# A change to a kernel

A Trainium2 kernel in raw Bass. Each change is traced through the code before it is run; then its result is given, and at the end why.

## The inputs

From the reference program:

~~~python
D_MODEL = 1024
BATCH = 1
SEQ = 512
DEPTH = 2
RW_HEADS = 8
RW_HEAD_DIM = 64
RW_W = RW_HEADS * RW_HEAD_DIM
DECAY_LORA = 64
ICLR_LORA = 64
GATE_LORA = 128
LNX_EPS = 64e-5
RW_COLS = 3 * RW_W + DECAY_LORA + ICLR_LORA + GATE_LORA
POOL_GROUPS = 4
POOL_W = 512
POOL_GW = POOL_W // POOL_GROUPS
POOL_WINDOWS = (2, 4, 8, 16)
POOL_MAXW = 16
CONV_W = 512
CONV_K = 3
ATT_HQ = 8
ATT_HKV = 2
ATT_G = ATT_HQ // ATT_HKV
ATT_HD = 64
ATT_WINDOW = 128
ATT_BLOCK = 128
ROPE_THETA = 10000.0
ATT_COLS = (ATT_HQ + 2 * ATT_HKV) * ATT_HD
N_BRANCH = 4
GATE_COLS = N_BRANCH * D_MODEL
IN_COLS = RW_COLS + POOL_W + 3 * CONV_W + ATT_COLS + GATE_COLS
IN_SPLITS = (RW_COLS, RW_COLS + POOL_W, RW_COLS + POOL_W + 3 * CONV_W, RW_COLS + POOL_W + 3 * CONV_W + ATT_COLS)
D_FF = ((8 * D_MODEL // 3 + 255) // 256) * 256
NORM_EPS = 1e-6
kernel_name = 'hybrid_gated_parallel_block'
~~~

The reference program's inputs, by name, type and shape:

~~~text
x: float32 [1, 512, 1024]
positions: int32 [1, 512]
norm1_g: float32 [2, 1024]
w_in: float32 [2, 1024, 8704]
shift_mu: float32 [2, 1792]
w_decay_up: float32 [2, 64, 512]
w0: float32 [2, 512]
a_up: float32 [2, 64, 512]
a0: float32 [2, 512]
g_up: float32 [2, 128, 512]
k_k: float32 [2, 512]
k_a: float32 [2, 512]
r_k: float32 [2, 8, 64]
lnx_g: float32 [2, 512]
lnx_b: float32 [2, 512]
w_rwkv_out: float32 [2, 512, 1024]
pool_w: float32 [2, 4, 128, 128]
pool_scale: float32 [2, 512]
w_pool_out: float32 [2, 512, 1024]
conv_w: float32 [2, 3, 512]
w_conv_out: float32 [2, 512, 1024]
q_norm_g: float32 [2, 64]
k_norm_g: float32 [2, 64]
sinks: float32 [2, 8]
w_attn_out: float32 [2, 512, 1024]
w_o: float32 [2, 1024, 1024]
norm2_g: float32 [2, 1024]
w_ffn_gate: float32 [2, 1024, 2816]
w_ffn_up: float32 [2, 1024, 2816]
w_ffn_down: float32 [2, 2816, 1024]
~~~

## The kernel

This version passes the check below. Parts that the changes do not touch are left out, as marked.

~~~python
from contextlib import ExitStack
import math
import concourse.bass as bass
from concourse import mybir
F32 = mybir.dt.float32
F32R = mybir.dt.float32r
I32 = mybir.dt.int32
U8 = mybir.dt.uint8
ACT = mybir.ActivationFunctionType
ALU = mybir.AluOpType
AX = mybir.AxisListType.X
LAYERS = 2
SEQ = 512
D_MODEL = 1024
KT = D_MODEL // 128
RW_W = 512
IN_COLS = 8704
IN_TILES = IN_COLS // 128
# ... lines 19 to 21 left out
GATE_T0 = ATT_T0 + 768 // 128
# ... lines 23 to 27 left out
D_FF = 2816
FT = D_FF // 128
# ... lines 30 to 32 left out
MASKED = -1e30
# ... lines 34 to 58 stand in the diff
_c = 0
# ... lines 60 to 78 left out
MASK_COLS = _c
# ... lines 80 to 85 stand in the diff
        def place(name, shape, dt, offset=None):
            size = mybir.dt.size(dt)
            for n in shape[1:]:
                size *= n
            if offset is None:
                offset = at[0]
                at[0] += (size + 63) // 64 * 64
# ... lines 93 to 98 stand in the diff
        cosT = place("cosT", [128, SEQ], F32)
        sinT = place("sinT", [128, SEQ], F32)
        raw = place("raw", [128, RING, CB * 128], F32)
        w_hi = place("w_hi", [128, RING, CB * 128], F32R)
        w_lo = place("w_lo", [128, RING, CB * 128], F32R)
        h_hi = place("h_hi", [128, KT, SEQ], F32R)
        h_lo = place("h_lo", [128, KT, SEQ], F32R)
        mixed = place("mixed", [128, KT, SEQ], F32)
# ... lines 107 to 110 left out
        one_minus_ka = place("one_minus_ka", [128, 4], F32)
# ... lines 112 to 119 stand in the diff
        mx_hi = place("mx_hi", [128, KT, SEQ], F32R, U + 16 * KB)
# ... lines 121 to 125 left out
        acc = [ctx.enter_context(nc.psum_tensor(f"acc{i}", [128, 512], F32)) for i in range(ACCS)]
        aux = [ctx.enter_context(nc.psum_tensor(f"aux{i}", [128, 512], F32)) for i in range(4)]
        def con(name, w=None):
            c = CON[name]
            return consts[:, c:c + (w or 128)]
        def msk(name, i=0, w=128):
            c = MSK[name] + i * w
            return masks[:, c:c + w]
# ... lines 134 to 141 left out
        def R(i, n=512):
            return workR[:, :, :].rearrange("p s n -> p (s n)")[:, i * 512:i * 512 + n]
        def sems(names):
            made = {n: ctx.enter_context(nc.semaphore(n)) for n in names.split()}
            nums = [s.num for s in made.values()]
            assert max(nums) - min(nums) == len(nums) - 1
# ... lines 148 to 154 stand in the diff
            "st_A st_R st_B st_K st_V st_G st_bonus "
            "cs_ready y_full y_hi_ready y_ready pool_raw pool_mm qraw_ready qsq_ready qssq_done qvar_ready "
            "qroot_ready qn_ready rot_done qk_ready v_turned v_ready vpad_ready "
            "scores_done scores_read negmax_ready exp_done probs_ready turned pt_a pt_v pv_done yd_hi_ready yd_ready "
# ... lines 159 to 165 stand in the diff
            def __init__(self, eng, sem):
                self.eng, self.sem, self.n = eng, sem, 0
# ... lines 168 to 250 left out
        def blocks_pe(pe, bank, first, rhs, chunk0, slot0=0, ready=None):
# ... lines 252 to 264 left out
        h_rhs = [(h_hi[:, k, :], h_lo[:, k, :]) for k in range(KT)]
        def group_pe(pe, tile, bank0, chunk0, slot0, rhs, free):
            if free:
                pe.wait_ge(L["acc_free"], tile - ACCS + 1)
            blocks_pe(pe, acc[bank0], 0, h_rhs, chunk0, slot0)
            if free:
                pe.wait_ge(L["acc_free"], tile - ACCS + 2)
# ... lines 272 to 274 left out
            act.wait_ge(L["acc_free"], tile - 2)
# ... lines 276 to 281 left out
            dve.tensor_tensor(out if first else tmp, sg, acc[bank0 + 1][:, :], ALU.mult).then_inc(L["acc_free"], 2)
            if not first:
                dve.wait_ge(L["acc_free"], tile + 2)
                dve.tensor_tensor(out, out, tmp, ALU.add).then_inc(L["mixed_ready"], 1)
        def branch_loop(eng, n0, tile0, chunk0, what, rhs=None, sg=None, tmp=None):
            with eng.Fori(0, 2) as it:
                for g in range(4):
                    tile = it * 8 + (tile0 + 2 * g)
                    chunk = it * (4 * C_GROUP) + (chunk0 + C_GROUP * g)
                    slot0 = (C_GROUP * g) % RING
                    bank0 = 2 * g % ACCS
                    n = it * 4 + (n0 + g + 1)
                    if what == "pe":
                        group_pe(eng, tile, bank0, chunk, slot0, rhs, True)
                    if what == "act":
                        if g >= 0:
                            group_act(eng, n, tile, bank0, chunk + 2, sg[g % 2])
                    if what == "dve":
                        out = mixed[:, bass.ds(it * 4 + g, 1), :].rearrange("p a n -> p (a n)")
                        group_dve(eng, n, tile, bank0, chunk + 3, sg[g % 2], tmp, out, False)
        def load_chunks(sp, layer, c0, c1):
            stream = w_dram.rearrange("l c p n -> (l c) p n")
            def load(c, s, rel):
                if rel is not None:
                    sp.wait_ge(L["split_ready"], rel)
                sp.dma_start(raw[:, s, :], stream[bass.ds(layer * CHUNKS + c, 1)].rearrange("a p n -> (a p) n"))\
                    .then_inc(L[f"raw{s}"], 16)
            if c0 == 0:
# ... lines 310 to 315 stand in the diff
        def split_chunks(pool, c0, c1):
            def split(s, loaded, free, done):
                pool.wait_ge(L[f"raw{s}"], loaded)
                if free is not None:
                    pool.wait_ge(L["chunk_done"], free)
                pool.tensor_tensor(w_hi[:, s, :], raw[:, s, :], con("ones", 1).broadcast_to([128, CB * 128]), ALU.mult).then_inc(L["split_hi"], 1)
                pool.wait_ge(L["split_hi"], done)
                pool.tensor_tensor(w_lo[:, s, :], raw[:, s, :], w_hi[:, s, :].bitcast(F32), ALU.subtract)\
                    .then_inc(L["split_ready"], 1)
            if c0 == 0:
                for s in range(RING):
                    split(s, 16, None, s + 1)
                c0 = RING
            with pool.Fori(c0 // RING, c1 // RING) as r:
                for s in range(RING):
                    split(s, r * 16 + 16, r * RING + (s - RING + 1), r * RING + (s + 1))
        with nc.Fori(0, LAYERS) as layer:
            with nc.Block() as block:
# ... lines 334 to 355 left out
                @block.sync
# ... lines 357 to 366 stand in the diff
                    def proj(tile, ready=None):
                        if tile >= ACCS:
                            pe.wait_ge(L["acc_free"], tile - ACCS + 1)
# ... lines 370 to 438 left out
                    for b in range(TT):
                        mm = pe.transpose(aux[0][:, b * 128:b * 128 + 128], qraw[5 % 3][:, b * 128:b * 128 + 128],
                                          con("eye"))
# ... lines 442 to 448 stand in the diff
                    pe.wait_ge(L["y_ready"], 8)
                    for n in range(8):
# ... lines 451 to 475 left out
                        for pr in range(2):
                            for tj in range(2):
                                for blk in range(2):
                                    src = pr * 512 + tj * 256 + blk * 128
                                    mm = pe.matmul(aux[0][64 * pr:64 * pr + 64, tj * 128:tj * 128 + 128],
# ... lines 481 to 489 stand in the diff
                    def done(tile):
                        act.wait_ge(L["chunk_done"], last_chunk(tile))
# ... lines 492 to 530 left out
                        act.activation(kkn_, kkn_, ACT.Sqrt).then_inc(L["kk_root"], 1)
# ... lines 532 to 538 stand in the diff
                        act.activation(Cs, acc[(T_CONV + 3 * j) % ACCS][:, :], ACT.Copy).then_inc(L["cs_ready"], 1)
# ... lines 540 to 567 left out
                    for n in range(8):
# ... lines 569 to 579 left out
# ... lines 580 to 589 stand in the diff
                def _(dve):
# ... lines 591 to 599 left out
                        dve.wait_ge(L["chunk_done"], last_chunk(tile))
# ... lines 601 to 608 left out
                    for j in range(4):
# ... lines 610 to 645 left out
# ... lines 646 to 653 stand in the diff
# ... lines 654 to 732 left out
                    def mix_in(n):
                        t = T_MIX + 2 * n
                        group_dve(dve, n + 1, t, t % ACCS, last_chunk(t + 1), sgA[n % 2], tmpA, mixed[:, n % 8, :],
                                  n < 8)
                    sinks = params[:, COL["sinks"]:COL["sinks"] + 8].rearrange("p (j q) -> p q j", q=2)
                    for n in range(8):
# ... lines 739 to 766 left out
# ... lines 767 to 777 stand in the diff
                    dve.memset(state[:, 0], 0.0)
            with nc.Fori(0, TT) as tt:
                with nc.Block() as block:
# ... lines 781 to 786 left out
                    blk = lambda i: R(i, 1024).rearrange("p (j g c n) -> p j g c n", j=4, g=2, c=2)
# ... lines 788 to 800 stand in the diff
                            sp.dma_start(out, scratch[a][bass.ds(tt, 1)].rearrange("a p j n -> (a p) j n"))\
                                .then_inc(S[name], 16)
                        load(SA, AR[:, :, 0, :], "in_AR")
                        load(SR, AR[:, :, 1, :], "in_AR")
# ... lines 805 to 814 stand in the diff
                        pool.wait_ge(S["zeroed"], 6)
                        pool.wait_ge(S["tokB_ready"], 1)
                        for c in range(2):
                            pool.tensor_copy(Bblk[rows(c), :, :, c, :], Btok[rows(c)]).then_inc(S["blk_ready"], 1)
# ... lines 819 to 824 stand in the diff
                                pool.tensor_copy(nMTblk[rows(c), :, g, c, :], nMA[rows(c), g, :, 64:128])\
# ... lines 826 to 831 stand in the diff
                            for j in range(4):
                                mm = pe.transpose(bank4(aux[i])[:, j, :], src[:, j, :], con("eye"))
                            mm.then_inc(S["turned4"], 1)
                        free = ("tokA_ready", "tokB_ready", "tokK_ready", "tokV_ready")
                        def gram(src, sem, done):
                            for g in range(2):
                                for i in range(2):
                                    b = 2 * g + i
                                    done(b)
                                    for j in range(2 * i, 2 * i + 2):
                                        mm = pe.matmul(aux[b][:, (j % 2) * 256:(j % 2) * 256 + 256], src[rows(g), j, :],
                                                       AR[rows(g), j, :, :].rearrange("p w t -> p (w t)"),
# ... lines 844 to 901 stand in the diff
                                pe.matmul(bank4(aux[2])[rows(g), j, :], Ktok[:, j, g, :],
# ... lines 903 to 906 left out
                        def advance(c, bank):
# ... lines 908 to 911 left out
                            mm.then_inc(S["s_mm"], 1)
# ... lines 913 to 918 stand in the diff
                            for j in range(4):
                                out = bank4(aux[3])[rows(g), j, :]
                                pe.matmul(out, Vtok[:, j, g, :], GK[:, g, j, 1, :], start=True, stop=False)
# ... lines 922 to 936 stand in the diff
# ... lines 937 to 939 left out
# ... lines 940 to 948 stand in the diff
                        act.wait_ge(S["y_mm"], 1)
                        act.activation(yv.rearrange("p j t -> p (j t)"), aux[3][:, :], ACT.Copy).then_inc(S["y_read"], 1)
                        act.wait_ge(S["yvar"], 1)
# ... lines 952 to 957 stand in the diff
# ... lines 958 to 964 left out
                        def gram(out, sem, b):
                            g, i = divmod(b, 2)
                            dve.wait_ge(S[sem], b + 1)
# ... lines 968 to 1005 stand in the diff
# ... lines 1006 to 1009 left out
                        for c in range(2):
# ... lines 1011 to 1014 left out
# ... lines 1015 to 1021 stand in the diff
                            .then_inc(S["yc_ready"], 1)
# ... lines 1023 to 1032 stand in the diff
                        step(dve.tensor_tensor(yv, yv, bonus, ALU.add))
                        dve.tensor_tensor(yv, yv, gf, ALU.mult).then_inc(S["yout_ready"], 1)
# ... lines 1035 to 1053 stand in the diff
                        blocks_pe(pe, acc[m % ACCS], 0, [(mx_hi[:, k, :], mx_lo[:, k, :]) for k in range(KT)],
# ... lines 1055 to 1062 left out
                    for m in range(KT):
                        pe.wait_ge(L["acc_free"], T_DOWN + m - ACCS + 1)
                        first = m * FT
                        blocks_pe(pe, acc[m % ACCS], first, [(hid_hi[:, k, :], hid_lo[:, k, :]) for k in range(FT)],
# ... lines 1067 to 1076 stand in the diff
                    act.wait_ge(L["h2"], KT)
                    with act.Fori(0, FT // 2) as it:
# ... lines 1079 to 1082 left out
                        for i in range(2):
                            act.wait_ge(L["hid_full"], it * 2 + (i + 1))
                            act.activation(hid_hi[:, bass.ds(it * 2 + i, 1), :].rearrange("p a n -> p (a n)"), tC[i],
                                           ACT.Copy).then_inc(L["hid_hi_ready"], 1)
# ... lines 1087 to 1097 stand in the diff
                            .then_inc(L["acc_free"], 1)
                    dve.wait_ge(L["acc_free"], T_FFN)
# ... lines 1100 to 1103 left out
                            dve.tensor_tensor(tC[i], sgC[i], acc[2 * i][:, :], ALU.mult).then_inc(L["acc_free"], 1)
# ... lines 1105 to 1127 left out
    L = w.shape[0]
    return w.reshape(L, rows, 128, cols, 128).transpose(0, 3, 1, 2, 4)
def weight_stream(inp):
    import numpy as np
    w_in = tile_blocks(inp["w_in"], KT, IN_TILES)
    order = [12, 13] + [i for j in range(4) for i in (j, 4 + j, 8 + j)]
    order += [i for j in range(4) for i in (CONV_T0 + 4 + j, CONV_T0 + 8 + j, CONV_T0 + j)]
# ... lines 1135 to 1150 stand in the diff
    return np.ascontiguousarray(s.reshape(L, n // CB, CB, 128, 128).transpose(0, 1, 3, 2, 4)).reshape(L, n // CB, 128, CB * 128)
def small_params(inp):
    import numpy as np
    L = inp["x"].shape[0] and inp["w_in"].shape[0]
# ... lines 1155 to 1158 left out
    parts = [col(inp["norm1_g"]), col(inp["norm2_g"]), col(inp["shift_mu"]), col(inp["w0"]), col(inp["a0"]),
             col(inp["k_k"]), col(inp["k_a"]), col(inp["r_k"].reshape(L, -1)), col(inp["lnx_g"]), col(inp["lnx_b"]),
             col(inp["pool_scale"]), cw, twice(inp["q_norm_g"]), twice(inp["k_norm_g"]), sinks,
             np.concatenate([inp["w_decay_up"], inp["a_up"]], axis=1), inp["g_up"],
             inp["pool_w"].transpose(0, 2, 1, 3).reshape(L, 128, 512)]
# ... lines 1164 to 1170 left out
    same = row // CHUNK == col // CHUNK
    eye = (row == col)
# ... lines 1173 to 1185 left out
    pair = (row // 2 == col // 2) & (row > col)
# ... lines 1187 to 1212 left out
~~~

## The check

Each version is built for the chip and then run in the instruction-level simulator with its race detector on. The run must end, and the outputs must be finite and agree with the reference within bounds. A version can fail by a data race, a semaphore race, a deadlock, NaN or inf, wrong values, a read of memory that it has not written, or a refusal by the build. The simulator fills memory that was never written with NaN and refuses most reads of bytes that still belong to an earlier tile. The race detector takes semaphore waits and drains, with what follows from them, as order. Queue order serves between TensorE's matmuls and transposes, except in the row-tile case below; on another engine it does not order a compute instruction's write after an earlier compute instruction's read, whatever the distance. It also counts as data races, when nothing orders them, two engines on one PSUM bank and 32-partition quadrant, reads included; two matmuls from different row tiles of one tiling mode into one bank and quadrant; and two Pool instructions in which different Q7 cores both read or both write the same 16 partitions, the cores being counted from each operand's start partition. A wait on an engine's compute instruction covers its earlier compute instructions. Most reads of SBUF or PSUM bytes last written under another tensor's name are refused, padding included.

## Change 1, to the kernel above

~~~diff
--- before.py
+++ after.py
@@ -34,25 +34,28 @@
 TT = SEQ // 128
 CB = 4
 RING = 4
-BRANCH_ORDER = (2, 1, 3, 0)
+BRANCH_ORDER = (2, 1, 0)
+SCAN_BRANCH = 3
 PROJ_TILES = GATE_T0
 C_PROJ = PROJ_TILES * KT // CB
 C_GROUP = (KT + 4) // CB
 C_BRANCH = KT * C_GROUP
-C_BEFORE_RWKV = C_PROJ + 3 * C_BRANCH
+C_BEFORE_RWKV = C_PROJ + 2 * C_BRANCH
 C_WO = C_BEFORE_RWKV + C_BRANCH
 C_FFN = C_WO + KT * KT // CB
 C_DOWN = C_FFN + 2 * FT * KT // CB
-CHUNKS = C_DOWN + KT * FT // CB
+C_SCAN = C_DOWN + KT * FT // CB
+C_STEP = C_BRANCH // TT
+CHUNKS = C_SCAN + C_BRANCH
 BLOCKS = CHUNKS * CB
-assert all(c % RING == 0 for c in (C_PROJ, C_BRANCH, C_BEFORE_RWKV, C_WO, C_FFN, C_DOWN, CHUNKS))
+assert all(c % RING == 0 for c in (C_PROJ, C_BRANCH, C_BEFORE_RWKV, C_WO, C_FFN, C_DOWN, C_SCAN))
 ACCS = 4
 T_RW = 14
 T_CONV = T_RW
 T_POOL = T_CONV + 12
 T_ATT = T_POOL + 4
 T_MIX = PROJ_TILES
-T_MIX_A = T_MIX + 2 * KT * 3
+T_MIX_A = T_MIX + 2 * KT * 2
 T_WO = T_MIX_A + 2 * KT
 T_FFN = T_WO + KT
 T_DOWN = T_FFN + 2 * FT
@@ -80,6 +83,7 @@
 def hybrid_gated_parallel_block(nc, x_dram, pos_dram, w_dram, params_dram, consts_dram, masks_dram, out_dram):
     DECAY = math.exp(-0.5)
     scratch = nc.dram_tensor("scratch", (7, TT, 128, 4, 128), F32, kind="Internal").ap()
+    x_keep = nc.dram_tensor("x_keep", (128, KT, SEQ), F32, kind="Internal").ap()
     SA, SR, SB, SK, SV, SG, SBON = range(7)
     with ExitStack() as ctx:
         at = [(nc.sbuf_base + 63) // 64 * 64]
@@ -93,6 +97,8 @@
             assert offset + size <= nc.sbuf_usable_end, (name, offset + size)
             return nc.alloc_sbuf_tensor_at(name, list(shape), dt, offset=offset)
         xT = place("xT", [128, KT, SEQ], F32)
+        yd_hi = place("yd_hi", [128, 4, SEQ], F32R, at[0] - KT * SEQ * 4)
+        yd_lo = place("yd_lo", [128, 4, SEQ], F32R, at[0] - KT * SEQ * 2)
         consts = place("consts", [128, CONST_COLS], F32)
         masks = place("masks", [128, MASK_COLS], U8)
         params = place("params", [128, PARAM_COLS], F32)
@@ -112,8 +118,8 @@
         U = at[0]
         KB = 1024
         workA = place("workA", [128, 24, 512], F32, U)
-        y3_hi = place("y3_hi", [128, 3, 4, SEQ], F32R, U + 48 * KB)
-        y3_lo = place("y3_lo", [128, 3, 4, SEQ], F32R, U + 72 * KB)
+        y2_hi = place("y2_hi", [128, 2, 4, SEQ], F32R, U + 48 * KB)
+        y2_lo = place("y2_lo", [128, 2, 4, SEQ], F32R, U + 64 * KB)
         ya_hi = place("ya_hi", [128, 4, SEQ], F32R, U)
         ya_lo = place("ya_lo", [128, 4, SEQ], F32R, U + 8 * KB)
         workR = place("workR", [128, 40, 512], F32, U + 16 * KB)
@@ -148,7 +154,7 @@
             return made, range(min(nums), max(nums) + 1)
         setup, _ = sems("const_loaded x_loaded pos_loaded out_stored setup_step angle_ready")
         L, layer_sems = sems(
-            "param_loaded raw0 raw1 raw2 raw3 split_hi split_ready chunk_done acc_free "
+            "param_loaded x_kept x_back raw0 raw1 raw2 raw3 split_hi split_ready chunk_done acc_free "
             "sq1 ssq1 var1 root1 hf1 hh1 h1 sq2 ssq2 var2 root2 hf2 hh2 h2 "
             "vstep astep praw_ready lora_in_ready lora_done sig_done g_done L_ready Lprev_ready E_done "
             "kksq_ready kkssq_done kk_clamped kk_root rk_ready rk_done staged "
@@ -159,7 +165,8 @@
             "gate_sig mixed_ready mx_hi_ready mx_ready sig_ffn hid_full hid_hi_ready hid_ready")
         S, scan_sems = sems(
             "in_AR in_B in_K in_V in_GB zeroed turned4 tokA_ready tokB_ready tokK_ready tokV_ready "
-            "gramB gramB_ready gramT base_ready gramK gramK_ready tkv_done tkv_ready "
+            "step_raw0 step_raw1 step_raw2 step_raw3 step_hi step_split step_chunk step_sig "
+            "gramB gramB_ready base_ready base_turned m_ready gramK gramK_ready tkv_done tkv_ready "
             "lx lx_ready lm lm_ready ma_done nma_ready blk_ready blk2_ready reff_mm reff_ready pt_mm pt_ready q_mm q_ready wcl_ready "
             "s_mm s_ready y_mm y_read mean_mm yc_ready var_mm yvar yroot yout_ready ya_hi_ready rstep")
         class Step:
@@ -310,6 +317,8 @@
                 for s in range(RING):
                     load(s, s, None)
                 c0 = RING
+            if c0 == c1:
+                return
             with sp.Fori(c0 // RING, c1 // RING) as r:
                 for s in range(RING):
                     load(r * RING + s, s, r * RING + (s - RING + 1))
@@ -357,10 +366,13 @@
                 def _(sp):
                     sp.dma_start(params[:, :], params_dram[bass.ds(layer, 1)].rearrange("a p n -> (a p) n"))\
                         .then_inc(L["param_loaded"], 16)
-                    load_chunks(sp, layer, 0, C_BEFORE_RWKV + 2 * RING)
+                    load_chunks(sp, layer, 0, RING)
+                    sp.dma_start(x_keep, xT[:, :, :]).then_inc(L["x_kept"], 16)
+                    load_chunks(sp, layer, RING, C_BEFORE_RWKV)
+                    sp.wait_ge(L["x_kept"], 16)
                 @block.gpsimd
                 def _(pool):
-                    split_chunks(pool, 0, C_BEFORE_RWKV + RING)
+                    split_chunks(pool, 0, C_BEFORE_RWKV)
                 @block.tensor
                 def _(pe):
                     norm_pe(pe, 1, SQ)
@@ -442,7 +454,7 @@
                     mm.then_inc(L["v_turned"], 1)
                     def group(n):
                         group_pe(pe, T_MIX + 2 * n, 2 * n % ACCS, C_PROJ + C_GROUP * n, C_GROUP * n % RING,
-                                 [(y3_hi[:, n // 8, k, :], y3_lo[:, n // 8, k, :]) for k in range(4)], True)
+                                 [(y2_hi[:, n // 8, k, :], y2_lo[:, n // 8, k, :]) for k in range(4)], True)
                     pe.wait_ge(L["v_ready"], 1)
                     pe.wait_ge(L["vpad_ready"], 3)
                     pe.wait_ge(L["qk_ready"], 5)
@@ -481,9 +493,6 @@
                                                    vtok[:, b + blk, 64 * jj:64 * jj + 64], pT[:, src:src + 128],
                                                    start=(blk == 0), stop=(blk == 1))
                         mm.then_inc(L["pv_done"], 1)
-                    pe.wait_ge(L["yd_ready"], 8)
-                    branch_loop(pe, 16, T_MIX + 32, C_PROJ + 2 * C_BRANCH, "pe",
-                                rhs=[(y3_hi[:, 2, k, :], y3_lo[:, 2, k, :]) for k in range(4)])
                 @block.scalar
                 def _(act):
                     norm_act(act, 1, SQ, RSTD, HF)
@@ -532,7 +541,7 @@
                     store(3)
                     def high(i):
                         act.wait_ge(L["y_full"], i + 1)
-                        act.activation(y3_hi[:, i // 4, i % 4, :], yf[i % 2], ACT.Copy).then_inc(L["y_hi_ready"], 1)
+                        act.activation(y2_hi[:, i // 4, i % 4, :], yf[i % 2], ACT.Copy).then_inc(L["y_hi_ready"], 1)
                     for j in range(4):
                         done(T_CONV + 3 * j)
                         act.wait_ge(L["acc_free"], T_CONV + (3 * j - 1 if j else 0))
@@ -580,10 +589,11 @@
                         act.activation(pT[:, 0:512], aux[2][:, :], ACT.Copy).then_inc(L["pt_a"], 1)
                         gate(2 * n + 1)
                         act.wait_ge(L["pv_done"], n + 1)
-                        act.activation(y3_hi[:, 2, 2 * jj:2 * jj + 2, b * 128:b * 128 + 128],
+                        if n == 0:
+                            act.wait_ge(L["x_kept"], 16)
+                        act.activation(yd_hi[:, 2 * jj:2 * jj + 2, b * 128:b * 128 + 128],
                                        aux[0][:, 0:256].rearrange("p (t n) -> p t n", t=2), ACT.Copy)\
                             .then_inc(L["yd_hi_ready"], 1)
-                    branch_loop(act, 16, T_MIX + 32, C_PROJ + 2 * C_BRANCH, "act", sg=sgA)
                     for name in ("A", "R", "B", "K", "V", "G", "bonus"):
                         act.wait_ge(L[f"st_{name}"], 64)
                 @block.vector
@@ -646,8 +656,8 @@
                         dve.tensor_tensor(bonus_, aux[0][:, :], v_, ALU.mult).then_inc(L["staged"], 1)
                     def low(i):
                         dve.wait_ge(L["y_hi_ready"], i + 1)
-                        dve.tensor_tensor(y3_lo[:, i // 4, i % 4, :], yf[i % 2],
-                                          y3_hi[:, i // 4, i % 4, :].bitcast(F32), ALU.subtract)\
+                        dve.tensor_tensor(y2_lo[:, i // 4, i % 4, :], yf[i % 2],
+                                          y2_hi[:, i // 4, i % 4, :].bitcast(F32), ALU.subtract)\
                             .then_inc(L["y_ready"], 1)
                     step(dve.memset(cu[:, 0:2], 0.0))
                     for j in range(4):
@@ -767,11 +777,10 @@
                         mix_in(2 * n + 1)
                         dve.wait_ge(L["yd_hi_ready"], n + 1)
                         tok = slice(b * 128, b * 128 + 128)
-                        dve.tensor_tensor(y3_lo[:, 2, 2 * jj:2 * jj + 2, tok],
+                        dve.tensor_tensor(yd_lo[:, 2 * jj:2 * jj + 2, tok],
                                           aux[0][:, 0:256].rearrange("p (t n) -> p t n", t=2),
-                                          y3_hi[:, 2, 2 * jj:2 * jj + 2, tok].bitcast(F32), ALU.subtract)\
+                                          yd_hi[:, 2 * jj:2 * jj + 2, tok].bitcast(F32), ALU.subtract)\
                             .then_inc(L["yd_ready"], 1)
-                    branch_loop(dve, 16, T_MIX + 32, C_PROJ + 2 * C_BRANCH, "dve", sg=sgA, tmp=tmpA)
             with nc.Block() as block:
                 @block.vector
                 def _(dve):
@@ -788,13 +797,20 @@
                     Bblk, Vblk, nMTblk = blk(21), blk(23), blk(25)
                     AR = R(27, 1024).rearrange("p (j w t) -> p j w t", j=4, w=2)
                     feat = lambda i: R(i).rearrange("p (j t) -> p j t", j=4)
-                    Bf, Kf, Vf, gf, bonus = (feat(i) for i in (29, 30, 31, 32, 33))
-                    Reff = feat(34)
+                    Bf, Kf, Vf = (feat(i) for i in (29, 30, 31))
+                    gf, bonus = feat(8), feat(9)
+                    sgS, tmpS = [R(32), R(33)], R(34)
                     PT, Qs = (R(i).rearrange("p (j c n) -> p j c n", j=4, c=2) for i in (35, 36))
                     yv, y1, y2 = feat(37), feat(38), feat(39)
                     rows = lambda g: slice(64 * g, 64 * g + 64)
                     bank4 = lambda b: b[:, :].rearrange("p (j t) -> p j t", j=4)
-                    LEVELS = 5
+                    LEVELS = (2, 4, 8, 16, 32)
+                    def half(ap, l, second):
+                        return ap.rearrange("p j (b two n) -> p j b two n", two=2, n=LEVELS[l])[:, :, :, second, :]
+                    def half1(ap, l, second):
+                        return ap.rearrange("p (b two n) -> p b two n", two=2, n=LEVELS[l])[:, :, second, :]
+                    def packed(bank, l, second):
+                        return bank[:, 256 * second:256 * second + 256].rearrange("p (j b n) -> p j b n", j=4, n=LEVELS[l])
                     @block.sync
                     def _(sp):
                         def load(a, out, name):
@@ -805,10 +821,31 @@
                         load(SB, Bf, "in_B")
                         load(SK, Kf, "in_K")
                         load(SV, Vf, "in_V")
+                        stream = w_dram.rearrange("l c p n -> (l c) p n")
+                        for c in range(C_STEP):
+                            if c >= RING:
+                                sp.wait_ge(S["step_split"], c - RING + 1)
+                            sp.dma_start(raw[:, c % RING, :],
+                                         stream[bass.ds(layer * CHUNKS + tt * C_STEP + (C_SCAN + c), 1)]
+                                         .rearrange("a p n -> (a p) n")).then_inc(S[f"step_raw{c % RING}"], 16)
+                        sp.wait_ge(S["ma_done"], 2)
                         load(SG, gf, "in_GB")
                         load(SBON, bonus, "in_GB")
                     @block.gpsimd
                     def _(pool):
+                        def split(c):
+                            s = c % RING
+                            pool.wait_ge(S[f"step_raw{s}"], 16 * (c // RING + 1))
+                            if c >= RING:
+                                pool.wait_ge(S["step_chunk"], c - RING + 1)
+                            pool.tensor_tensor(w_hi[:, s, :], raw[:, s, :], con("ones", 1).broadcast_to([128, CB * 128]),
+                                               ALU.mult).then_inc(S["step_hi"], 1)
+                            pool.wait_ge(S["step_hi"], c + 1)
+                            pool.tensor_tensor(w_lo[:, s, :], raw[:, s, :], w_hi[:, s, :].bitcast(F32), ALU.subtract)\
+                                .then_inc(S["step_split"], 1)
+                        for c in range(RING):
+                            split(c)
+                        pool.wait_ge(S["step_split"], RING)
                         for t in (Bblk, Vblk, nMTblk):
                             pool.memset(t[0:64, :, :, 1, :], 0.0).then_inc(S["zeroed"], 1)
                             pool.memset(t[64:128, :, :, 0, :], 0.0).then_inc(S["zeroed"], 1)
@@ -819,6 +856,10 @@
                         pool.wait_ge(S["tokV_ready"], 1)
                         for c in range(2):
                             pool.tensor_copy(Vblk[rows(c), :, :, c, :], Vtok[rows(c)]).then_inc(S["blk_ready"], 1)
+                        pool.wait_ge(S["blk_ready"], 4)
+                        for c in range(RING, C_STEP):
+                            split(c)
+                        pool.wait_ge(S["step_split"], C_STEP)
                         pool.wait_ge(S["nma_ready"], 2)
                         for c in range(2):
                             for g in range(2):
@@ -826,6 +867,22 @@
                                     .then_inc(S["blk2_ready"], 1)
                     @block.tensor
                     def _(pe):
+                        filled = [0]
+                        def fill(n):
+                            for i in range(filled[0], filled[0] + n):
+                                grp, k = divmod(i, 12)
+                                c, b = divmod(i, CB)
+                                if b == 0:
+                                    pe.wait_ge(S["step_split"], c + 1)
+                                bank = acc[2 * grp + (k >= KT)]
+                                hi, lo = h_rhs[k] if k < KT else (yd_hi[:, k - KT, :], yd_lo[:, k - KT, :])
+                                wh, wl = (w[:, c % RING, b * 128:b * 128 + 128] for w in (w_hi, w_lo))
+                                pe.matmul(bank[:, :], wh, hi, start=(k in (0, KT)), stop=False)
+                                pe.matmul(bank[:, :], wh, lo, start=False, stop=False)
+                                mm = pe.matmul(bank[:, :], wl, hi, start=False, stop=(k in (KT - 1, KT + 3)))
+                                if b == CB - 1:
+                                    mm.then_inc(S["step_chunk"], 1)
+                            filled[0] += n
                         for i, (src, name) in enumerate(((AR[:, :, 0, :], "in_AR"), (Bf, "in_B"), (Kf, "in_K"),
                                                          (Vf, "in_V"))):
                             pe.wait_ge(S[name], 32 if i == 0 else 16)
@@ -844,58 +901,64 @@
                                                        start=True, stop=True)
                                     mm.then_inc(S[sem], 1)
                         gram(Bf, "gramB", lambda b: pe.wait_ge(S[free[b]], 1))
+                        gram(Kf, "gramK", lambda b: pe.wait_ge(S["gramB_ready"], b + 1))
+                        fill(2)
                         for g in range(2):
-                            pe.wait_ge(S["gramB_ready"], 2 * g + 1)
+                            pe.wait_ge(S["base_ready"], g + 1)
+                            pe.wait_ge(S["gramK_ready"], 2 * g + 1)
                             for j in range(4):
-                                mm = pe.matmul(bank4(aux[2 * g])[:, j, :], AR[rows(g), j, 0, :], Bf[rows(g), j, :],
-                                               start=True, stop=True)
-                            mm.then_inc(S["gramT"], 1)
-                        pe.wait_ge(S["base_ready"], 2)
-                        pe.wait_ge(S["gramB_ready"], 4)
-                        gram(Kf, "gramK", lambda b: None)
+                                mm = pe.transpose(bank4(aux[2 * g])[:, j, :], MT[:, g, j, :], con("eye"))
+                            mm.then_inc(S["base_turned"], 1)
                         pe.wait_ge(S["gramK_ready"], 4)
                         for g in range(2):
                             for j in range(4):
                                 mm = pe.matmul(aux[1][:, (4 * g + j) * 64:(4 * g + j) * 64 + 64], GK[:, g, j, 0, :],
                                                Vtok[:, j, g, :], start=True, stop=True)
                         mm.then_inc(S["tkv_done"], 1)
-                        for l in range(LEVELS):
+                        fill(1)
+                        last = len(LEVELS) - 1
+                        for l in range(len(LEVELS)):
                             for g in range(2):
-                                pe.wait_ge(S["base_ready"], 2) if l == 0 else pe.wait_ge(S["lm_ready"], 4 * (l - 1) + 2 * g + 2)
+                                if l == 0:
+                                    pe.wait_ge(S["m_ready"], g + 1)
+                                else:
+                                    pe.wait_ge(S["lm_ready"], 4 * (l - 1) + 2 * g + 2)
                                 for j in range(4):
                                     mm = pe.matmul(bank4(aux[2 * g])[:, j, :], GB[:, g, j, 0, :], M[:, g, j, :],
                                                    start=True, stop=True)
                                 mm.then_inc(S["lx"], 1)
                             if l == 0:
                                 pe.wait_ge(S["tkv_ready"], 1)
+                            fill(2 if l < 4 else 1)
                             for g in range(2):
                                 pe.wait_ge(S["lx_ready"], 2 * l + g + 1)
-                                if l < LEVELS - 1:
-                                    for j in range(4):
-                                        pe.matmul(bank4(aux[2 * g])[:, j, :], MT[:, g, j, :], X[:, g, j, :],
-                                                  start=True, stop=True)
                                 for j in range(4):
-                                    mm = pe.matmul(bank4(aux[2 * g + 1])[:, j, :], X[:, g, j, :], MT[:, g, j, :],
-                                                   start=True, stop=True)
+                                    if l < last:
+                                        pe.matmul(packed(aux[2 * g + 1], l, 0)[:, j], MT[:, g, j, :],
+                                                  half1(X[:, g, j, :], l, 0), start=True, stop=True)
+                                    mm = pe.matmul(packed(aux[2 * g + 1], l, 1)[:, j], X[:, g, j, :],
+                                                   half1(MT[:, g, j, :], l, 1), start=True, stop=True)
                                 mm.then_inc(S["lm"], 1)
+                        fill(1)
                         for g in range(2):
-                            pe.wait_ge(S["lm_ready"], 4 * (LEVELS - 1) + g + 1)
+                            pe.wait_ge(S["lm_ready"], 4 * last + g + 1)
                             for j in range(4):
                                 mm = pe.matmul(bank4(aux[2 * g])[:, j, :], MT[:, g, j, :], MAin[:, g, j, :],
                                                start=True, stop=True)
                             mm.then_inc(S["ma_done"], 1)
+                        fill(1)
                         pe.wait_ge(S["nma_ready"], 2)
-                        for g in range(2):
-                            for j in range(4):
-                                mm = pe.matmul(bank4(aux[1])[rows(g), j, :], nMA[:, g, j, 0:64], GB[:, g, j, 1, :],
-                                               start=True, stop=True)
-                        mm.then_inc(S["reff_mm"], 1)
                         pe.wait_ge(S["blk_ready"], 4)
                         for g in range(2):
                             for j in range(4):
                                 mm = pe.matmul(bank4(aux[0])[rows(g), j, :], nMA[:, g, j, 0:64],
                                                Bblk[:, j, g].rearrange("p c n -> p (c n)"), start=True, stop=True)
                         mm.then_inc(S["pt_mm"], 1)
+                        for g in range(2):
+                            for j in range(4):
+                                mm = pe.matmul(bank4(aux[1])[rows(g), j, :], nMA[:, g, j, 0:64], GB[:, g, j, 1, :],
+                                               start=True, stop=True)
+                        mm.then_inc(S["reff_mm"], 1)
                         pe.wait_ge(S["blk2_ready"], 4)
                         for g in range(2):
                             for j in range(4):
@@ -913,6 +976,7 @@
                         pe.wait_ge(S["pt_ready"], 1)
                         advance(0, aux[0])
                         pe.wait_ge(S["reff_ready"], 1)
+                        fill(2)
                         pe.wait_ge(S["s_ready"], 1)
                         advance(1, aux[1])
                         for g in range(2):
@@ -922,15 +986,19 @@
                                 pe.matmul(out, nMA[:, g, j, 64:128], GB[:, g, j, 1, :], start=False, stop=False)
                                 for c in range(2):
                                     mm = pe.matmul(bank4(aux[3])[rows(g), j, 64 * c:64 * c + 64], state[rows(g), c, j, :],
-                                                   Reff[rows(g), j, 64 * c:64 * c + 64], start=False, stop=(c == 1))
+                                                   AR[rows(g), j, 1, 64 * c:64 * c + 64], start=False, stop=(c == 1))
                         mm.then_inc(S["y_mm"], 1)
+                        fill(2)
                         pe.wait_ge(S["y_read"], 1)
                         pe.wait_ge(S["q_ready"], 1)
                         pe.matmul(aux[2][:, :], con("same_head"), yv.rearrange("p j t -> p (j t)"), start=True, stop=True)\
                             .then_inc(S["mean_mm"], 1)
+                        fill(2)
                         pe.wait_ge(S["yc_ready"], 2)
                         pe.matmul(aux[3][:, :], con("same_head"), y1.rearrange("p j t -> p (j t)"), start=True, stop=True)\
                             .then_inc(S["var_mm"], 1)
+                        fill(4)
+                        assert filled[0] == C_STEP * CB
                     @block.scalar
                     def _(act):
                         act.wait_ge(S["turned4"], 1)
@@ -940,9 +1008,14 @@
                         act.wait_ge(S["turned4"], 3)
                         act.activation(Ktok.rearrange("p j g c -> p (j g c)"), aux[2][:, :], ACT.Copy)\
                             .then_inc(S["tokK_ready"], 1)
+                        for g in range(2):
+                            act.wait_ge(S["base_turned"], g + 1)
+                            act.activation(M[:, g], bank4(aux[2 * g]), ACT.Copy).then_inc(S["m_ready"], 1)
                         act.wait_ge(S["tkv_done"], 1)
                         act.activation(MAin[:, :, :, 64:128], aux[1][:, :].rearrange("p (g j c) -> p g j c", g=2, j=4),
                                        ACT.Copy).then_inc(S["tkv_ready"], 1)
+                        act.wait_ge(S["step_chunk"], 2)
+                        act.activation(sgS[0], acc[0][:, :], ACT.Sigmoid).then_inc(S["step_sig"], 1)
                         for g in range(2):
                             act.wait_ge(S["ma_done"], g + 1)
                             act.activation(nMA[:, g], bank4(aux[2 * g]), ACT.Copy, scale=-1.0).then_inc(S["nma_ready"], 1)
@@ -952,6 +1025,8 @@
                         act.activation(y1, y1, ACT.Sqrt).then_inc(S["yroot"], 1)
                         act.wait_ge(S["yout_ready"], 1)
                         act.activation(ya_hi[:, :, bass.ds(tt * 128, 128)], yv, ACT.Copy).then_inc(S["ya_hi_ready"], 1)
+                        act.wait_ge(S["step_chunk"], 5)
+                        act.activation(sgS[1], acc[2][:, :], ACT.Sigmoid).then_inc(S["step_sig"], 1)
                     @block.vector
                     def _(dve):
                         step = Step(dve, S["rstep"])
@@ -968,38 +1043,44 @@
                             dve.tensor_tensor(out[:, g, 2 * i:2 * i + 2].rearrange("p j w t -> p j (w t)"),
                                               aux[b][:, :].rearrange("p (j n) -> p j n", j=2), both, ALU.mult)\
                                 .then_inc(S[sem + "_ready"], 1)
-                            dve.wait_ge(S[sem + "_ready"], b + 1)
                         for b in range(4):
                             gram(GB, "gramB", b)
                         for g in range(2):
+                            dve.wait_ge(S["gramB_ready"], 2 * g + 2)
                             step(dve.tensor_tensor(MT[:, g], GB[:, g, :, 0, :], four(msk("pair_t")), ALU.mult))
-                            step(dve.tensor_tensor(MT[:, g], four(con("eye")), MT[:, g], ALU.subtract))
-                            dve.wait_ge(S["gramT"], g + 1)
-                            step(dve.tensor_tensor(M[:, g], bank4(aux[2 * g]), four(msk("pair")), ALU.mult))
-                            dve.tensor_tensor(M[:, g], four(con("eye")), M[:, g], ALU.subtract).then_inc(S["base_ready"], 1)
-                            dve.wait_ge(S["base_ready"], g + 1)
+                            dve.tensor_tensor(MT[:, g], four(con("eye")), MT[:, g], ALU.subtract)\
+                                .then_inc(S["base_ready"], 1)
                         for b in range(4):
                             gram(GK, "gramK", b)
-                        for l in range(LEVELS):
+                        for l in range(len(LEVELS)):
                             for g in range(2):
                                 dve.wait_ge(S["lx"], 2 * l + g + 1)
                                 dve.tensor_tensor(X[:, g], bank4(aux[2 * g]), four(msk("levels", l)), ALU.mult)\
                                     .then_inc(S["lx_ready"], 1)
                             for g in range(2):
                                 dve.wait_ge(S["lm"], 2 * l + g + 1)
-                                if l < LEVELS - 1:
-                                    dve.tensor_tensor(M[:, g], M[:, g], bank4(aux[2 * g]), ALU.subtract)\
-                                        .then_inc(S["lm_ready"], 1)
-                                dve.tensor_tensor(MT[:, g], MT[:, g], bank4(aux[2 * g + 1]), ALU.subtract)\
-                                    .then_inc(S["lm_ready"], 1)
-                                dve.wait_ge(S["lm_ready"], 4 * l + 2 * g + 2 if l < LEVELS - 1 else 4 * l + g + 1)
-                        dve.wait_ge(S["reff_mm"], 1)
-                        dve.tensor_tensor(Reff, bank4(aux[1]), AR[:, :, 1, :], ALU.add).then_inc(S["reff_ready"], 1)
+                                if l < len(LEVELS) - 1:
+                                    dve.tensor_tensor(half(M[:, g], l, 0), half(M[:, g], l, 0), packed(aux[2 * g + 1], l, 0),
+                                                      ALU.subtract).then_inc(S["lm_ready"], 1)
+                                dve.tensor_tensor(half(MT[:, g], l, 1), half(MT[:, g], l, 1), packed(aux[2 * g + 1], l, 1),
+                                                  ALU.subtract).then_inc(S["lm_ready"], 1)
+                                dve.wait_ge(S["lm_ready"],
+                                            4 * l + 2 * g + 2 if l < len(LEVELS) - 1 else 4 * l + g + 1)
+                        mixed_out = lambda i: mixed[:, bass.ds(tt * 2 + i, 1), :].rearrange("p a n -> p (a n)")
+                        def mix_in(i):
+                            dve.wait_ge(S["step_sig"], i + 1)
+                            dve.wait_ge(S["step_chunk"], 3 * i + 3)
+                            step(dve.tensor_tensor(tmpS, sgS[i], acc[2 * i + 1][:, :], ALU.mult))
+                            step(dve.tensor_tensor(mixed_out(i), mixed_out(i), tmpS, ALU.add))
+                        mix_in(0)
                         dve.wait_ge(S["pt_mm"], 1)
                         eye2 = con("eye2", 64).unsqueeze(1).broadcast_to([128, 8, 64])
                         dve.tensor_tensor(PT.rearrange("p j c n -> p (j c) n"),
                                           aux[0][:, :].rearrange("p (a n) -> p a n", a=8), eye2, ALU.add)\
                             .then_inc(S["pt_ready"], 1)
+                        dve.wait_ge(S["reff_mm"], 1)
+                        dve.tensor_tensor(AR[:, :, 1, :], bank4(aux[1]), AR[:, :, 1, :], ALU.add)\
+                            .then_inc(S["reff_ready"], 1)
                         dve.wait_ge(S["q_mm"], 1)
                         dve.wait_ge(S["wcl_ready"], 1)
                         w8 = wcl[:, :, :].rearrange("p j c -> p (j c)").unsqueeze(2).broadcast_to([128, 8, 64])
@@ -1015,7 +1096,6 @@
                             if c == 1:
                                 dve.wait_ge(S["y_mm"], 1)
                             dve.tensor_tensor(state[:, 1 - c], part, Qs[:, :, c, :], ALU.add).then_inc(S["s_ready"], 1)
-                            dve.wait_ge(S["s_ready"], c + 1)
                         lanes = lambda name: params[:, COL[name]:COL[name] + 4].unsqueeze(2).broadcast_to([128, 4, 128])
                         dve.wait_ge(S["mean_mm"], 1)
                         dve.scalar_tensor_tensor(yv, bank4(aux[2]), -1.0 / 64, yv, ALU.mult, ALU.add)\
@@ -1023,10 +1103,10 @@
                         dve.wait_ge(S["yc_ready"], 1)
                         dve.tensor_tensor(y1, yv, yv, ALU.mult).then_inc(S["yc_ready"], 1)
                         step(dve.tensor_tensor(yv, yv, lanes("lnx_g"), ALU.mult))
+                        dve.wait_ge(S["in_GB"], 32)
+                        step(dve.tensor_tensor(bonus, bonus, lanes("lnx_b"), ALU.add))
                         dve.wait_ge(S["var_mm"], 1)
                         dve.tensor_scalar(y1, bank4(aux[3]), 1.0 / 64, LNX_EPS, ALU.mult, ALU.add).then_inc(S["yvar"], 1)
-                        dve.wait_ge(S["in_GB"], 32)
-                        step(dve.tensor_tensor(bonus, bonus, lanes("lnx_b"), ALU.add))
                         dve.wait_ge(S["yroot"], 1)
                         step(dve.reciprocal(y1, y1))
                         step(dve.tensor_tensor(yv, yv, y1, ALU.mult))
@@ -1035,19 +1115,22 @@
                         dve.wait_ge(S["ya_hi_ready"], 1)
                         step(dve.tensor_tensor(ya_lo[:, :, bass.ds(tt * 128, 128)], yv,
                                                ya_hi[:, :, bass.ds(tt * 128, 128)].bitcast(F32), ALU.subtract))
+                        mix_in(1)
                 nc.all_engine_barrier(sems_to_clear=scan_sems)
             with nc.Block() as block:
                 SQ, RSTD, HF = [tmpN[:, 0, :], tmpN[:, 1, :]], tmpN[:, 2, :], [tmpN[:, 3, :], tmpN[:, 4, :]]
                 sgC, tC = [tmpF[:, 0, :], tmpF[:, 1, :]], [tmpF[:, 2, :], tmpF[:, 3, :]]
                 @block.sync
                 def _(sp):
-                    load_chunks(sp, layer, C_BEFORE_RWKV + 2 * RING, CHUNKS)
+                    load_chunks(sp, layer, C_BEFORE_RWKV, C_BEFORE_RWKV + RING)
+                    sp.dma_start(xT[:, :, :], x_keep).then_inc(L["x_back"], 16)
+                    load_chunks(sp, layer, C_BEFORE_RWKV + RING, C_SCAN)
                 @block.gpsimd
                 def _(pool):
-                    split_chunks(pool, C_BEFORE_RWKV + RING, CHUNKS)
+                    split_chunks(pool, C_BEFORE_RWKV, C_SCAN)
                 @block.tensor
                 def _(pe):
-                    branch_loop(pe, 24, T_MIX_A, C_BEFORE_RWKV, "pe",
+                    branch_loop(pe, 16, T_MIX_A, C_BEFORE_RWKV, "pe",
                                 rhs=[(ya_hi[:, k, :], ya_lo[:, k, :]) for k in range(4)])
                     for m in range(KT):
                         pe.wait_ge(L["acc_free"], T_WO + m - ACCS + 1)
@@ -1067,10 +1150,10 @@
                                   C_DOWN, 0)
                 @block.scalar
                 def _(act):
-                    branch_loop(act, 24, T_MIX_A, C_BEFORE_RWKV, "act", sg=sgC)
+                    branch_loop(act, 16, T_MIX_A, C_BEFORE_RWKV, "act", sg=sgC)
                     for m in range(KT):
                         if m % 4 == 0:
-                            act.wait_ge(L["mixed_ready"], 16 + KT)
+                            act.wait_ge(L["mixed_ready"], 2 * KT)
                         act.activation(mx_hi[:, m, :], mixed[:, m, :], ACT.Copy).then_inc(L["mx_hi_ready"], 1)
                     act.wait_ge(L["acc_free"], T_FFN)
                     norm_act(act, 2, SQ, RSTD, HF)
@@ -1087,11 +1170,12 @@
                 @block.vector
                 def _(dve):
                     step = Step(dve, L["astep"])
-                    branch_loop(dve, 24, T_MIX_A, C_BEFORE_RWKV, "dve", sg=sgC, tmp=tC[0])
+                    branch_loop(dve, 16, T_MIX_A, C_BEFORE_RWKV, "dve", sg=sgC, tmp=tC[0])
                     for m in range(KT):
                         dve.wait_ge(L["mx_hi_ready"], m + 1)
                         dve.tensor_tensor(mx_lo[:, m, :], mixed[:, m, :], mx_hi[:, m, :].bitcast(F32), ALU.subtract)\
                             .then_inc(L["mx_ready"], 1)
+                    dve.wait_ge(L["x_back"], 16)
                     for m in range(KT):
                         dve.wait_ge(L["chunk_done"], last_chunk(T_WO + m))
                         dve.tensor_tensor(xT[:, m, :], xT[:, m, :], acc[m % ACCS][:, :], ALU.add)\
@@ -1135,16 +1219,16 @@
     order += [POOL_T0 + g for g in range(4)] + [ATT_T0 + i for i in range(6)]
     parts = [w_in[:, i] for i in order]
     outs = {b: tile_blocks(inp[n], 4, KT) for b, n in enumerate(("w_rwkv_out", "w_pool_out", "w_conv_out", "w_attn_out"))}
+    groups = lambda b: [w for m in range(KT) for w in (w_in[:, GATE_T0 + KT * b + m], outs[b][:, m])]
     for b in BRANCH_ORDER:
-        for m in range(KT):
-            parts += [w_in[:, GATE_T0 + KT * b + m], outs[b][:, m]]
+        parts += groups(b)
     w_o = tile_blocks(inp["w_o"], KT, KT)
     parts += [w_o[:, m] for m in range(KT)]
     gate, up = (tile_blocks(inp[n], KT, FT) for n in ("w_ffn_gate", "w_ffn_up"))
     for f in range(FT):
         parts += [gate[:, f], up[:, f]]
     down = tile_blocks(inp["w_ffn_down"], FT, KT)
-    parts += [down[:, m] for m in range(KT)]
+    parts += [down[:, m] for m in range(KT)] + groups(SCAN_BRANCH)
     s = np.concatenate(parts, axis=1)
     L, n = s.shape[:2]
     assert n == BLOCKS
~~~

### Trace

1. Hunks in order.
 - Constants: the attention branch (3) leaves BRANCH_ORDER; its weights move to the stream's end at C_SCAN, C_STEP chunks per `tt`.
 - `x_keep`: DRAM tensor.
 - `yd_hi`/`yd_lo` laid over `xT`; `y3_*` becomes `y2_*`.
 - Semaphores: `x_kept`, `x_back`, `step_*`, `base_turned` and `m_ready` added; `gramT` removed.
 - `load_chunks`: early return.
 - First block: saves xT, drops one `branch_loop` on PE, ACT and DVE.
 - Scan: gf/bonus at R(8), R(9); sgS/tmpS at R(32..34); Reff in AR; M made by transposing MT; half-width level updates in `aux[2g+1]`; `fill` in acc[0..3]; Pool splits; `mix_in`.
 - Last block: xT restored, counts shifted. Host: stream order.

2. Constants. GATE_T0 = (8704-4096)/128 = 36, so C_PROJ = 72, C_GROUP = 3, C_BRANCH = 24, C_BEFORE_RWKV = 120, C_WO = 144, C_FFN = 160, C_DOWN = 248, C_SCAN = 292, CHUNKS = 316. Each asserted value divides by 4. C_STEP = 6 chunks = 24 blocks = two groups of 8 gate and 4 output blocks. The host appends `groups(SCAN_BRANCH)` last, 12 blocks per m. Step `tt` therefore holds m = 2tt and 2tt+1, matching `mixed_out(i)`.

3. Ring handover. `load_chunks(sp, layer, 0, RING)` returns after four loads; the second call runs r = 1..29, ending at chunk 119. Pool splits 0..119. In the last block r = 30 waits `split_ready` 117..120, which the first block reaches. `chunk_done` waits are 117..120 also, and PE consumes 120 chunks there. Scan chunks use separate semaphores, so these counts stay in step.

4. Tile counts. T_MIX = 36 and T_MIX_A = 68, a multiple of 4, so bank mapping holds. The first PE wait there is 65 against 68 frees. `mixed_ready`: 8 from the second branch plus 8 from the last, equal to `2 * KT`. `n0` = 16 follows sixteen earlier groups.

5. Are yd writes over live xT? xT occupies 16384 bytes just below `at[0]`; `yd_hi` takes its first 8192, `yd_lo` the rest. ACT runs `act.wait_ge(L["x_kept"], 16)` before its first yd write; DVE's write follows `yd_hi_ready`, so the save is ordered before both. Norm reads precede h1 and the projections. PE reads yd in the scan under yd's own name, after the block ends. The last block's `sp.dma_start(xT[:, :, :], x_keep)` rewrites all xT, and DVE waits `x_back` before adding. The setup wait for `x_loaded` is in left-out lines. sp's closing `x_kept` wait orders the DRAM write before the read.

6. Step loads. c = 4 waits `step_split` 1, c = 5 waits 2; slot 0's raw is then read by both split instructions. Pool's split(4) waits `step_raw0` 32 and `step_chunk` 1, split(5) `step_chunk` 2. Two DMAs share `step_raw0`, but the second is issued after the first was waited for. Full-width splits neighbour half-partition memsets and copies, where Q7 cores differ: `pool.wait_ge(S["step_split"], RING)`, `pool.wait_ge(S["blk_ready"], 4)` and `pool.wait_ge(S["step_split"], C_STEP)` stand at the three borders.

7. fill totals: 2, 1, 2+2+2+2+1, 1, 1, 2, 2, 2, 4 = 24, as asserted. Blocks done: after level 0, 5 (chunk 0 ends); after level 2, 9 (chunk 1 ends); after level 4, 12 (chunk 2 ends). acc[0] holds blocks 0..7, acc[1] 8..11, acc[2] 12..19, acc[3] 20..23. ACT's sigmoid waits 2 and 5; DVE's `mix_in` waits 3 and 6. Each reader meets a finished bank.

8. Could that cycle? PE reaches `step_chunk` 2 and 3 without nMA. ACT then does its sigmoid and serves `ma_done`; DVE's `mix_in(0)` precedes PT, and needs only those. Pool's split(4) and split(5) need chunks 0 and 1, done before `blk2_ready` is wanted. Block 16 wants `step_split` 5, posted before `blk2_ready`. sp's `ma_done` wait follows all six loads, and `in_GB` is wanted only after the mean. No cycle.

9. Gram and base. DVE order is gramB 0..3, base 0..1, gramK 0..3. PE's gramK waits `gramB_ready` b+1 per bank. The removed per-gram wait protected GB for MT; `dve.wait_ge(S["gramB_ready"], 2 * g + 2)` replaces it. Transposes into aux[0] and aux[2] wait `base_ready` and `gramK_ready` 1 and 3, after DVE's read of those banks. ACT copies M before `m_ready`; lx waits it. M equals MT transposed, since B^T A is the transpose of A^T B with `pair_t` against `pair`.

10. Half updates. For l = 0, n = 2: 32 pieces of 2, 64 columns per j, four j in 256 columns, two halves filling bank 512. For n = 32: 2 pieces. X has rows in the second half and columns in the first; M·X touches only first-half columns, and X^T·MT only second-half ones. The omitted halves are zero provided the `levels` mask, built in left-out lines, has that form. Operands match: rhs [128, b, n], output contiguous; DVE takes one PSUM input with j and b mergeable.

11. Level ordering. `lm_ready` gains 4 per level, and lx waits 4(l-1)+2g+2. At l = 4 only MT updates, 17 and 18; PE waits 16+g+1. aux[1] at level 0 is protected by `tkv_ready`; X is rewritten after a later lx, which covers PE's earlier reads.

12. gf/bonus at R(8..9). Slot definitions are left out, but the load waits `ma_done` 2, after PE's last M and MT reads; if those slots are M, as GB and GK of four slots each ahead of it would give, the overwrite is safe. R(32..34) are freed by the moves of gf, bonus and Reff. AR is overwritten after `reff_mm`, later on PE than both grams; y reads it after `reff_ready`.

13. Swapped PT and Reff: aux[0] was read by ACT before `nma_ready` 2, aux[1] by DVE before `lm_ready` 17. Does dropping the trailing `s_ready` wait expose state? Chunk 1 starts after PE waited `s_ready` 1 and DVE saw the second `s_mm`, going by left-out lines for the latter; the write to state[0] waits `y_mm`; the barrier ends the step.

14. tmpS and `mixed` go through `step`, and `scan_sems` are cleared at the barrier after every raw load was waited for. No failure was found. The riskiest access is yd over xT, closed by the `x_kept` wait and by `x_back`; next is the R(8) load. The forecast is a pass, with the left-out slot map as residual doubt.

Verdict before the run: it passes the check (chance of passing: 82 in 100).

### Result

The version passed the check.

## Why change 1 passed

A near version failed with a data race:

~~~text
RaceCondition: Serialization hazard (Pool instruction with Q7 core 4 writing SBUF partitions 64-79 then Pool instruction with Q7 core 0 writing SBUF partitions 64-79): the earlier instruction is Pool instruction #253 and engine Pool is only synchronized with Pool instructions through #252 when the current instruction issues; two Q7 cores both reading, or both writing, the same 16 SBUF partitions at the same time can corrupt data and hang the Pool engine (seen on trn2 hardware). Make the Pool engine wait for the earlier instruction's completion before it issues the current one.
Earlier instruction:
[cut]
~~~

From that version to this one:

~~~diff
--- before.py
+++ after.py
@@ -846,4 +846,5 @@
                         for c in range(RING):
                             split(c)
+                        pool.wait_ge(S["step_split"], RING)
                         for t in (Bblk, Vblk, nMTblk):
                             pool.memset(t[0:64, :, :, 1, :], 0.0).then_inc(S["zeroed"], 1)
@@ -856,6 +857,8 @@
                         for c in range(2):
                             pool.tensor_copy(Vblk[rows(c), :, :, c, :], Vtok[rows(c)]).then_inc(S["blk_ready"], 1)
+                        pool.wait_ge(S["blk_ready"], 4)
                         for c in range(RING, C_STEP):
                             split(c)
+                        pool.wait_ge(S["step_split"], C_STEP)
                         pool.wait_ge(S["nma_ready"], 2)
                         for c in range(2):
~~~

The place that could most easily have broken is Pool's instruction stream in the scan. The change puts full-width splits, `w_lo[:, s, :]` from partition 0, beside half-width work such as `pool.memset(t[64:128, :, :, 0, :], 0.0)`. With cores counted from the operand's start, the split has core 4 write partitions 64-79 and the memset has core 0 write them.

The near version lacked `pool.wait_ge(S["step_split"], RING)`. Its message gives exactly that pair: core 4 on 64-79, then core 0, with Pool synchronized only through #252. That fits `split(3)`: its `step_hi` wait covers the `w_hi` write, and its `w_lo` write, likely #253, is uncovered. The cut message does not print the operands. The last border has the same core order, but the first comes earlier in the program.

The other two added waits guard the same rule: `blk_ready` 4 before `split(4)`, where the order is core 0 then core 4, and `step_split` C_STEP before the `nMTblk` copies. No run with either of them alone is shown.

The rule comes from the message and the stated check; the Trainium skill's GPSIMD page says consecutive Pool instructions are no barrier between cores. In the kernel before, splits and memsets stood in separate blocks.

On a chip. No chip run of this version is shown, and a pass in the simulator leaves that open.

The trace in hindsight. The forecast was right. Step 6 decided it: it names "where Q7 cores differ" and quotes all three waits that the near version lacked.



Recounted and holding: C_SCAN 292, CHUNKS 316, 24 filled blocks, `lm_ready` 17 and 18, 65 against 68 frees.

Step 14 ranks yd over xT as riskiest; the near run failed at one of step 6's borders instead.

Step 12 rested on a guessed slot map, step 10 on an unseen `levels` mask, step 13 on left-out lines for the second `s_mm`, step 5 on the left-out `x_loaded` wait. The pass settles these doubts for the simulator only.

To carry over. When full-width Pool instructions are moved next to Pool instructions that start at partition 64, count the Q7 cores from each operand's start and look for a Pool wait on the earlier one's completion at every border, in both orders; a wait that covers only the instruction before it is not enough.
